# A change to a kernel

A Trainium2 kernel in Tile for eight cores. Each change is traced through the code before it is run; then its result is given, and at the end why.

## The inputs

From the reference program:

~~~python
D_MODEL = 1024
BATCH = 1
SEQ = 2048
DEPTH = 1
N_ATTN_HEADS = 4
ATTN_HEAD_DIM = 64
ATTN_V_DIM = 2 * ATTN_HEAD_DIM
ATTN_WIDTH = N_ATTN_HEADS * ATTN_V_DIM
LRU_WIDTH = D_MODEL - ATTN_WIDTH
LRU_BLOCKS = 8
LRU_BLOCK_DIM = LRU_WIDTH // LRU_BLOCKS
LRU_CONV_WIDTH = 4
LRU_CONV_LEFT = 2
LRU_C = 8.0
N_DIRECTIONS = 2
IN_WIDTH = 3 * ATTN_WIDTH + 2 * LRU_WIDTH
D_FF = 2816
FFN_CONV_WIDTH = 3
FFN_CONV_LEFT = (FFN_CONV_WIDTH - 1) // 2
Q_BLOCK = 128
NORM_EPS = 1e-6
kernel_name = "hymba_diffattn_rglru_convglu_encoder"
_drawn_inputs = setup_float32
def setup_float32(seed: int = 0) -> dict:
    key = jax.random.key(0)
    ks = jax.random.split(key, 24)
    f32 = jnp.float32
    def nrm(k, shape, scale):
        return jax.random.normal(k, shape, f32) * scale
    a0 = jax.random.uniform(ks[12], (DEPTH, N_DIRECTIONS, LRU_WIDTH), f32, 0.9, 0.999)
    s0 = a0 ** (1.0 / LRU_C)
    lru_lambda = jnp.log(s0) - jnp.log1p(-s0)
    return {
        "x": jax.random.normal(ks[0], (BATCH, SEQ, D_MODEL), f32),
        "attn_norm_g": 1.0 + nrm(ks[1], (DEPTH, D_MODEL), 0.02),
        "w_in": nrm(ks[2], (DEPTH, D_MODEL, IN_WIDTH), D_MODEL ** -0.5),
        "lambda_q1": nrm(ks[3], (DEPTH, ATTN_HEAD_DIM), 0.1),
        "lambda_k1": nrm(ks[4], (DEPTH, ATTN_HEAD_DIM), 0.1),
        "lambda_q2": nrm(ks[5], (DEPTH, ATTN_HEAD_DIM), 0.1),
        "lambda_k2": nrm(ks[6], (DEPTH, ATTN_HEAD_DIM), 0.1),
        "subln_g": 1.0 + nrm(ks[7], (DEPTH, ATTN_V_DIM), 0.02),
        "lru_conv_w": nrm(ks[8], (DEPTH, LRU_CONV_WIDTH, LRU_WIDTH), LRU_CONV_WIDTH ** -0.5),
        "lru_conv_b": nrm(ks[9], (DEPTH, LRU_WIDTH), 0.02),
        "lru_w_a": nrm(ks[10], (DEPTH, N_DIRECTIONS, LRU_BLOCKS, LRU_BLOCK_DIM, LRU_BLOCK_DIM), LRU_BLOCK_DIM ** -0.5),
        "lru_b_a": nrm(ks[11], (DEPTH, N_DIRECTIONS, LRU_WIDTH), 0.1),
        "lru_w_x": nrm(ks[13], (DEPTH, N_DIRECTIONS, LRU_BLOCKS, LRU_BLOCK_DIM, LRU_BLOCK_DIM), LRU_BLOCK_DIM ** -0.5),
        "lru_b_x": nrm(ks[14], (DEPTH, N_DIRECTIONS, LRU_WIDTH), 0.1),
        "lru_lambda": lru_lambda,
        "w_out": nrm(ks[15], (DEPTH, D_MODEL, D_MODEL), D_MODEL ** -0.5),
        "ffn_norm_g": 1.0 + nrm(ks[16], (DEPTH, D_MODEL), 0.02),
        "w_up": nrm(ks[17], (DEPTH, D_MODEL, 2 * D_FF), D_MODEL ** -0.5),
        "ffn_conv_w": nrm(ks[18], (DEPTH, FFN_CONV_WIDTH, 2 * D_FF), FFN_CONV_WIDTH ** -0.5),
        "ffn_conv_b": nrm(ks[19], (DEPTH, 2 * D_FF), 0.02),
        "w_down": nrm(ks[20], (DEPTH, D_FF, D_MODEL), D_FF ** -0.5),
        "final_norm_g": 1.0 + nrm(ks[21], (D_MODEL,), 0.02),
    }
def setup_float32(seed=0):
    import zlib
    import numpy as np
    out = dict(_drawn_inputs(seed))
    spreads = {}
    factors = {'lambda_q1': 3.932,
     'lambda_k1': 2.854,
     'lambda_q2': 8.0,
     'subln_g': 5.196,
     'lru_b_a': 5.804,
     'lru_b_x': 4.545,
     'ffn_norm_g': 4.282,
     'ffn_conv_b': 4.373,
     'final_norm_g': 2.746}
    for name, (base, spread) in spreads.items():
        noise = np.random.default_rng([zlib.crc32(name.encode()), seed]).standard_normal(out[name].shape)
        drawn = base * np.exp(spread * noise) if base else spread * noise
        out[name] = __import__('jax').numpy.asarray(drawn.astype(out[name].dtype))
    for name, factor in factors.items():
        out[name] = (out[name] * factor).astype(out[name].dtype)
    return out
def setup_inputs():
    return {k: jnp.asarray(v).astype(jnp.bfloat16) for k, v in setup_float32(0).items()}
~~~

## The kernel

This version passes the check below.

~~~python
import numpy as np
import ml_dtypes
import concourse.bass as bass
import concourse.tile as tile
from concourse.kernels.custom_comms.operand import get_peer_info
from concourse.libnrt import ArmIdentity
from concourse import mybir
BF = mybir.dt.bfloat16
F32 = mybir.dt.float32
AF = mybir.ActivationFunctionType
ALU = mybir.AluOpType
AX = mybir.AxisListType
GROUPS = [list(range(8))]
EPS = 1e-6
D = 1024
S = 2048
DFF = 2816
KB = 1024
def input_shard_spec():
    ch = ("core_a", "core_b", "hbm")
    return {
        "x": (None, ch, None),
        "lru_conv_w": (None, None, ch),
        "lru_conv_b": (None, ch),
        "lru_w_a": (None, None, ch, None, None),
        "lru_b_a": (None, None, ch),
        "lru_w_x": (None, None, ch, None, None),
        "lru_b_x": (None, None, ch),
        "lru_lambda": (None, None, ch),
    }
def _tables():
    bf = ml_dtypes.bfloat16
    t = np.arange(S)
    hi, lo = (t // 128) * 128.0, (t % 128) * 1.0
    one, zero = np.ones(S), np.zeros(S)
    aug = np.zeros((8, 3, 5, S), np.float32)
    corr = np.zeros((8, 128, 128), np.float32)
    sc = np.zeros((8, 4), np.float32)
    j = np.arange(128)[:, None]
    i = np.arange(128)[None, :]
    for r in range(8):
        c = 8.0 * 2.0 ** (-2 * (r // 2 + 1))
        aug[r, 0] = np.stack([-c * hi, -c * lo, one, one, zero])
        aug[r, 1] = -aug[r, 0]
        aug[r, 1, 2:4] = -1.0
        aug[r, 2] = np.stack([one, one, c * hi, c * lo, one])
        corr[r] = -2.0 * c * np.maximum(j - i, 0)
        sc[r] = [1.0 - r % 2, -(r % 2), 0.0 if r == 0 else 1.0, 0.0 if r == 7 else 1.0]
    return aug.astype(bf), corr.astype(bf), sc
def kernel(tc, ins, outs):
    nc = tc.nc
    with tc.tile_pool(name="sb", bufs=1) as sb, tc.tile_pool(
        name="ps", bufs=1, space=bass.MemoryType.PSUM
    ) as ps:
        ET = mybir.EngineType
        with tc.manual_schedule(engines={ET.PE, ET.Activation, ET.DVE, ET.Pool, ET.SP}):
            _body(tc, nc, ins, outs, sb, ps)
def _body(tc, nc, ins, outs, sb, ps):
    pe, act, dve, pool, sp = nc.tensor, nc.scalar, nc.vector, nc.gpsimd, nc.sync
    cnt = [0]
    def T(shape, dt, off, name):
        cnt[0] += 1
        n = f"{name}_{cnt[0]}"
        return sb.tile(shape, dt, offset=off, name=n, tag=n)
    def P(shape, bank, name, dt=F32):
        cnt[0] += 1
        n = f"{name}_{cnt[0]}"
        return ps.tile(shape, dt, offset=bank * 2048, name=n, tag=n)
    cur = [0]
    def C(shape, dt, name):
        size = int(np.prod(shape[1:])) * (2 if dt == BF else 4)
        size = (size + 31) // 32 * 32
        t = T(shape, dt, cur[0], name)
        cur[0] += size
        return t
    pid = nc.partition_id()
    aug_np, corr_np, sc_np = _tables()
    id_d = nc.inline_tensor(np.eye(128).astype(ml_dtypes.bfloat16), name="id_tab")
    aug_d = nc.inline_tensor(aug_np, name="aug_tab")
    sc_d = nc.inline_tensor(sc_np, name="sc_tab")
    ct_d = nc.inline_tensor(corr_np, name="corr_tab")
    rowmax_d = nc.dram_tensor("rowmax", [16, 128], BF)
    halo_d = nc.dram_tensor("halo_rows", [8, 2, D], BF)
    ident_t = C([128, 128], BF, "ident")
    corr_t = C([128, 128], BF, "corr")
    ident, corr = ident_t[:], corr_t[:]
    ident2t = C([128, 64], BF, "ident2t")
    eps = C([128, 2], F32, "eps")
    sct = C([128, 4], F32, "sct")
    gatt = C([128, 8], BF, "gatt")
    gatt32 = C([128, 8], F32, "gatt32")
    gffn = C([128, 8], BF, "gffn")
    gffn32 = C([128, 8], F32, "gffn32")
    gsub = C([128, 1], BF, "gsub")
    gsub32 = C([128, 1], F32, "gsub32")
    gfin = C([128, 512], BF, "gfin")
    cwr = C([44, 4, 128], BF, "cwr")
    cw32 = C([128, 4, 44], F32, "cw32")
    lpar = C([128, 8], BF, "lpar")
    lpar32 = C([128, 8], F32, "lpar32")
    kk = C([128, 6], F32, "kk")
    wga = C([128, 2, 64], BF, "wga")
    wgx = C([128, 2, 64], BF, "wgx")
    dg = C([128, 2, 128], BF, "dg")
    lq = C([128, 4, 64], BF, "lq")
    lp = C([128, 2, 64], F32, "lp")
    ls = C([128, 4], F32, "ls")
    fac = C([128, 1], F32, "fac")
    ssq = C([128, 4], F32, "ssq")
    mhalf = C([128, 4], F32, "mhalf")
    half = C([128, 1], F32, "half")
    rs = C([128, 16], F32, "rs")
    rso = C([128, 8], F32, "rso")
    fss = C([128, 8], F32, "fss")
    ones2 = C([128, 2], BF, "ones2")
    ones = C([128, 128], BF, "ones")
    nmx = C([128, 2], BF, "nmx")
    gd = C([1, 4], F32, "gd")
    flag = C([1, 1], mybir.dt.int32, "flag")
    mxb = C([128, 16, 2], F32, "mxb")
    mxr = C([128, 16], F32, "mxr")
    nmax = C([128, 16], BF, "nmax")
    nmaxT = C([16, 128], BF, "nmaxT")
    fin_ss = C([128, 8], F32, "fin_ss")
    hcol = C([128, 8, 2], BF, "hcol")
    O_WOUT = 9 * KB
    assert cur[0] <= O_WOUT, cur[0]
    O_WUP = O_WOUT + 16 * KB
    O_WDN = O_WUP + 88 * KB
    O_R = O_WDN + 44 * KB
    cur[0] = O_R
    rQ = C([128, 8, 512], BF, "rQ")
    QR = C([128, 8, 256], BF, "QR")
    V = C([128, 16, 129], BF, "V")
    O_PT = cur[0]
    cur[0] += 6 * KB
    oS = [C([128, 8, 128], BF, "oS") for _ in range(2)]
    O_CS = cur[0]
    cS = [C([128, 8, 128], BF, "cS") for _ in range(2)]
    yr = C([128, 4, 256], BF, "yr")
    O_YSD = cur[0]
    ysd = C([64, 8, 256], BF, "ysd")
    cur[0] += 64
    xm = C([128, 2, D], BF, "xm")
    O_X2 = cur[0]
    x2 = C([128, 2, D], F32, "x2")
    O_TMP = cur[0]
    rG = T([64, 8, 256], BF, O_X2, "rG")
    win = T([128, 8, 2560], BF, O_WUP, "win")
    o = O_WUP + 44 * KB
    hT = T([128, 8, 256], BF, o, "hT")
    xs = T([128, 2, D], BF, o + 4 * KB, "xs")
    junk = T([128, 2, D], BF, o + 8 * KB, "junk")
    sV = T([128, 8, 2, 129], BF, o + 12 * KB, "sV")
    o = O_WUP + 66 * KB
    sX = T([64, 8, 256], BF, o, "sX")
    sG = T([64, 8, 256], BF, o + 4 * KB, "sG")
    sQ = T([64, 8, 512], BF, o + 8 * KB, "sQ")
    x = ins["x"]
    w_in = ins["w_in"]
    act.dma_start(out=lpar[:, 7:8], in_=ins["lru_lambda"].rearrange("o d c -> (d c) o"))
    act.dma_start(out=ident, in_=id_d[:, :])
    for t in range(2):
        sp.dma_start(out=xm[:, t, :], in_=x[0, t * 128 : (t + 1) * 128, :])
    sp.dma_start(out=gatt[:], in_=ins["attn_norm_g"][0, :].rearrange("(k p) -> p k", p=128))
    def load_win(c0, n):
        sp.dma_start(
            out=win[:, :, c0 : c0 + n], in_=w_in[0, :, c0 : c0 + n].rearrange("(k p) c -> p k c", p=128)
        )
    for c0 in (1536, 1792, 2048, 2304):
        load_win(c0, 256)
    sp.dma_start(out=wga[0:64], in_=ins["lru_w_a"][0, :, 0].rearrange("d i j -> i d j"))
    sp.dma_start(out=wgx[64:128], in_=ins["lru_w_x"][0, :, 0].rearrange("d i j -> i d j"))
    for c0 in (0, 512):
        load_win(c0, 256)
    for i, nm in enumerate(("lambda_q1", "lambda_k1", "lambda_q2", "lambda_k2")):
        sp.dma_start(out=lq[:, i, :], in_=ins[nm][:, :].to_broadcast([128, 64]))
    for d in range(2):
        pool.dma_start(out=lpar[64 * d : 64 * d + 64, 0:4], in_=ins["lru_conv_w"][0].rearrange("t c -> c t"))
        pool.dma_start(out=lpar[64 * d : 64 * d + 64, 4:5], in_=ins["lru_conv_b"].rearrange("o c -> c o"))
    pool.dma_start(out=lpar[:, 5:6], in_=ins["lru_b_a"].rearrange("o d c -> (d c) o"))
    pool.dma_start(out=lpar[:, 6:7], in_=ins["lru_b_x"].rearrange("o d c -> (d c) o"))
    warm = T([128, 512], BF, O_TMP, "warm")
    dve.memset(warm[:], 0.0)
    dve.memset(eps[:, 0:1], EPS)
    dve.memset(mhalf[:], -0.5)
    dve.memset(half[:], 0.5)
    xr = T([128, S + 4], BF, O_WDN, "xr")
    dve.memset(xr[64:128, 0:1], 0.0)
    dve.memset(xr[64:128, S + 1 : S + 4], 0.0)
    dve.memset(rQ[64:128].bitcast(mybir.dt.uint32), 0)
    dve.memset(QR[64:128].bitcast(mybir.dt.uint32), 0)
    dve.memset(ones[:], 1.0)
    dve.memset(ones2[:], 0.0)
    dve.memset(ones2[0:64, 0:1], 1.0)
    dve.memset(ones2[64:128, 1:2], 1.0)
    def warmup(n, bank=7):
        pw = P([128, 512], bank, "pwarm")
        for _ in range(n):
            pe.matmul(pw[:], warm[:, 0:128], warm[:], start=True, stop=True)
    warmup(16)
    def rstd(ap, eps=EPS):
        if eps:
            pool.tensor_scalar(ap, ap, eps, None, ALU.add)
        pool.tensor_tensor(ap, ap, mhalf[:, 0 : ap.shape[1]], ALU.pow)
    act.activation(junk[:, 0, :], xm[:, 0, :], AF.Square, scale=D**-0.5, accum_out=ssq[:, 0:1])
    dve.tensor_tensor_reduce(
        junk[:, 1, :], xm[:, 1, :], xm[:, 1, :], 1.0 / D, EPS, ALU.mult, ALU.add, ssq[:, 1:2]
    )
    dve.tensor_copy(gatt32[:], gatt[:])
    rstd(ssq[:, 0:1])
    rstd(ssq[:, 1:2], 0.0)
    for t in range(2):
        dve.tensor_scalar(xs[:, t, :], xm[:, t, :], ssq[:, t : t + 1], None, ALU.mult)
    for t in range(2):
        tp = [P([128, 4, 128], 2 * t + e, "tp", BF) for e in range(2)]
        for e in range(2):
            for k in range(4):
                pe.transpose(tp[e][:, k, :], xs[:, t, (4 * e + k) * 128 : (4 * e + k + 1) * 128], ident)
        for k in range(4):
            for e in range(2):
                dst, g = hT[:, 4 * e + k, t * 128 : (t + 1) * 128], gatt32[:, 4 * e + k : 4 * e + k + 1]
                if e:
                    act.activation(dst, tp[e][:, k, :], AF.Copy, scale=g)
                else:
                    dve.tensor_scalar(dst, tp[e][:, k, :], g, None, ALU.mult)
    dve.tensor_copy(kk[:, 0:1], lpar[:, 7:8])
    act.activation(kk[:, 1:2], kk[:, 0:1], AF.Abs)
    act.activation(kk[:, 1:2], kk[:, 1:2], AF.Exp, scale=-1.0)
    act.activation(kk[:, 1:2], kk[:, 1:2], AF.Ln, bias=1.0)
    warmup(4)
    dve.memset(xr[0:64, 0:2], 0.0)
    dve.memset(xr[0:64, S + 2 : S + 4], 0.0)
    dve.memset(sV[:, :, :, 128:129], 1.0)
    dve.tensor_scalar(kk[:, 2:3], kk[:, 0:1], -1.0, 0.0, ALU.mult, ALU.max)
    dve.tensor_tensor(kk[:, 3:4], kk[:, 1:2], kk[:, 2:3], ALU.add)
    dve.tensor_scalar(kk[:, 4:5], kk[:, 3:4], -4.0, None, ALU.mult)
    dve.tensor_scalar(kk[:, 5:6], kk[:, 3:4], 4.0, None, ALU.mult)
    kneg, kpos = kk[:, 4:5], kk[:, 5:6]
    nbk = [0]
    def proj(c0, name):
        nbk[0] += 1
        pg = P([128, 256], 4 + nbk[0] % 4, name)
        for k in range(8):
            pe.matmul(pg[:], win[:, k, c0 : c0 + 128], hT[:, k, :], start=k == 0, stop=k == 7)
        return pg
    def proj_q(m):
        pg = proj(128 * m, "pq")
        for e in range(2):
            dve.tensor_copy(sQ[:, 2 * m + e, 0:256], pg[64 * e : 64 * e + 64, :])
    def proj_k(m):
        pg = proj(512 + 128 * m, "pk")
        for e in range(2):
            dst, src = sQ[:, 2 * m + e, 256:512], pg[64 * e : 64 * e + 64, :]
            if m == 3:
                dve.tensor_copy(dst, src)
            else:
                act.copy(dst, src)
    def proj_v(t, e, eng):
        pv = P([128, 2, 128], (0, 1, 6, 7)[2 * t + e], "pv")
        for k in range(8):
            pe.matmul(
                pv[:], hT[:, k, t * 128 : (t + 1) * 128], win[:, k, 1024 + 256 * e : 1280 + 256 * e],
                start=k == 0, stop=k == 7,
            )
        dst = sV[:, 4 * e : 4 * e + 4, t, 0:128].rearrange("p (i c) n -> p i c n", c=2)
        src = pv[:].rearrange("p i (o n) -> p i o n", o=1).to_broadcast([128, 2, 2, 128])
        if eng is act:
            act.copy(dst, src)
        else:
            dve.tensor_copy(dst, src)
    def alltoall(dst, src, pattern="R p S c -> S p R c", **kw):
        with tc.collective(replica_groups=GROUPS, shared_outs=[dst], sems=1) as cc:
            (recv,) = cc.sems
            cc.remote_dma_broadcast_einops(dst, src, remote_sem=recv, rearrange=pattern, **kw)
            cc.wait_inc(recv, 16, acquire=[dst])
    xcb = T([128, S], BF, O_WDN + 5 * KB, "xcb")
    th_i = T([128, S], BF, O_WDN + 17 * KB, "th_i")
    aa = T([128, S], F32, O_WDN + 21 * KB, "aa")
    tau = T([128, S], BF, O_WDN + 29 * KB, "tau")
    uu = T([128, S], BF, O_WDN + 33 * KB, "uu")
    hh = T([128, S], BF, O_WDN + 9 * KB, "hh")
    def conv(c):
        px = P([128, 512], (0, 1, 7, 4)[c], "px")
        for t in range(2):
            o = c * 512 + 2 * t
            pe.matmul(px[:], dg[:, t, :], xr[:, o : o + 512], start=t == 0, stop=t == 1)
        dve.tensor_scalar(xcb[:, c * 512 : c * 512 + 512], px[:], lpar32[:, 4:5], None, ALU.add)
    def half(t, p):
        return t[:, p * 1024 : (p + 1) * 1024]
    prs = [None, None]
    def gates(p):
        prr, pri = P([128, 2, 512], 2, "prr"), P([128, 2, 512], 0, "pri")
        for c in range(2):
            for h, (w, pr) in enumerate(((wga, prr), (wgx, pri))):
                hs = slice(64 * h, 64 * h + 64)
                o = (2 * p + c) * 512
                pe.matmul(
                    pr[:, c, :], w[hs].rearrange("i d j -> i (d j)"), xcb[hs, o : o + 512], start=True, stop=True,
                    tile_position=(64 * h, 0),
                )
        prs[p] = prr[:].rearrange("p c n -> p (c n)")
        act.activation(prs[p], prs[p], AF.Tanh, bias=lpar32[:, 5:6], scale=0.5)
        act.activation(
            half(th_i, p), pri[:].rearrange("p c n -> p (c n)"), AF.Tanh, bias=lpar32[:, 6:7], scale=0.5
        )
    def gates_exp(p):
        act.activation(half(aa, p), prs[p], AF.Exp, bias=kneg, scale=kneg)
        act.activation(half(tau, p), prs[p], AF.Tanh, bias=kpos, scale=kpos)
    def gates_sq(p, eng):
        eng.tensor_tensor(half(uu, p), half(aa, p), half(aa, p), ALU.mult)
    def gates_x(p):
        dve.scalar_tensor_tensor(half(th_i, p), half(th_i, p), 1.0, half(xcb, p), ALU.add, ALU.mult)
    def gates_c2(p):
        dve.scalar_tensor_tensor(half(tau, p), half(uu, p), 1.0, half(tau, p), ALU.add, ALU.mult)
    def lru_sqrt():
        act.activation(tau[:], tau[:], AF.Sqrt, scale=0.25)
    def lru_u():
        for p in range(2):
            dve.tensor_tensor(half(uu, p), half(tau, p), half(th_i, p), ALU.mult)
    for m in range(4):
        pg = proj(1536 + 128 * m, "pxr")
        dve.tensor_copy(sX[:, 2 * m, :], pg[0:64, :])
        act.copy(sX[:, 2 * m + 1, :], pg[64:128, :])
    alltoall(xr[0:64, 2 : S + 2].rearrange("p (R c) -> p R c", R=8), sX[:])
    for c0 in (256, 768):
        pool.tensor_copy(win[0:1, 0, c0 : c0 + 1], xr[0:1, 2:3])
        load_win(c0, 256)
    for m in range(4):
        pg = proj(2048 + 128 * m, "pgr")
        for e in range(2):
            act.activation(sG[:, 2 * m + e, :], pg[64 * e : 64 * e + 64, :], AF.Gelu_apprx_tanh)
        if m == 1:
            dve.tensor_copy(lpar32[:], lpar[:])
            dve.tensor_scalar(lpar32[:, 5:7], lpar32[:, 5:7], 0.5, None, ALU.mult)
            for h in range(2):
                hs = slice(64 * h, 64 * h + 64)
                dve.tensor_copy(ident2t[hs, :], ident[hs, hs])
                for d in range(2):
                    for t in range(2):
                        dve.tensor_scalar(
                            dg[hs, t, 64 * d : 64 * d + 64], ident[hs, hs], lpar32[hs, 2 * t + h : 2 * t + h + 1],
                            None, ALU.mult,
                        )
    dve.tensor_tensor(lp[:], lq[:, 0:4:2, :], lq[:, 1:4:2, :], ALU.mult)
    dve.tensor_reduce(ls[:, 0:2], lp[:], AX.X, ALU.add)
    act.activation(ls[:, 2:4], ls[:, 0:2], AF.Exp)
    dve.tensor_copy(xr[64:128, 1 : S + 1], xr[0:64, 2 : S + 2])
    alltoall(rG[:], sG[:])
    for c0 in (1024, 1280):
        pool.tensor_copy(win[0:1, 0, c0 : c0 + 1], rG[0:1, 0, 0:1])
        load_win(c0, 256)
    for c in range(4):
        conv(c)
    pool.dma_start(out=corr, in_=ct_d[bass.ds(pid, 1), :, :].rearrange("o p f -> p (o f)"))
    pool.dma_start(out=sct[:], in_=sc_d[bass.ds(pid, 1), :].to_broadcast([128, 4]))
    for t_, i in ((rQ[64:69, :, 0:256], 0), (QR[64:69, :, :], 1), (rQ[64:69, :, 256:512], 2)):
        pool.dma_start(
            out=t_, in_=aug_d[bass.ds(pid, 1), i, :, :].rearrange("o r (R t) -> (o r) R t", R=8)
        )
    gates(0)
    proj_q(0)
    proj_k(0)
    gates_exp(0)
    gates_sq(0, pool)
    proj_q(1)
    gates_x(0)
    proj_k(1)
    proj_q(2)
    gates(1)
    proj_k(2)
    gates_exp(1)
    gates_c2(0)
    proj_q(3)
    proj_k(3)
    alltoall(rQ[0:64], sQ[:])
    pool.tensor_copy(QR[0:64, :, :], rQ[0:64, :, 0:256])
    gates_sq(1, dve)
    gates_c2(1)
    proj_v(0, 0, act)
    proj_v(0, 1, dve)
    lru_sqrt()
    proj_v(1, 0, dve)
    proj_v(1, 1, dve)
    alltoall(V[:].rearrange("p (R t) c -> p R (t c)", R=8), sV[:].rearrange("p S t c -> p S (t c)"))
    sq = T([128, 4, 512], BF, O_CS, "sq")
    for h in range(2):
        qk = rQ[0:64, 4 * h : 4 * h + 4, :]
        dve.tensor_tensor(sq[64 * h : 64 * h + 64], qk, qk, ALU.mult)
    dve.tensor_tensor(ls[:, 0:1], ls[:, 2:3], ls[:, 3:4], ALU.subtract)
    dve.tensor_scalar(ls[:, 1:2], ls[:, 0:1], 0.2, None, ALU.add)
    dve.scalar_tensor_tensor(fac[:], ls[:, 1:2], sct[:, 1:2], sct[:, 0:1], ALU.mult, ALU.add)
    sp.dma_start(out=gffn[:], in_=ins["ffn_norm_g"][0, :].rearrange("(k p) -> p k", p=128))
    sp.dma_start(out=gsub[:], in_=ins["subln_g"].rearrange("o p -> p o"))
    for t in range(3):
        sp.dma_start(out=cwr[:, t, :], in_=ins["ffn_conv_w"][0, t, :].rearrange("(k p) -> k p", p=128))
    sp.dma_start(out=cwr[:, 3, :], in_=ins["ffn_conv_b"][0, :].rearrange("(k p) -> k p", p=128))
    for h in range(2):
        sp.dma_start(
            out=gfin[64 * h : 64 * h + 64, :],
            in_=ins["final_norm_g"][512 * h : 512 * h + 512].rearrange("(o n) -> o n", o=1).to_broadcast([64, 512]),
        )
    wout = T([128, 8, D], BF, O_WOUT, "wout")
    w_out = ins["w_out"]
    pool.tensor_copy(wout[0:1, 0, 0:1], V[0:1, 0, 0:1])
    for f in range(4):
        sp.dma_start(out=wout[:, f, :], in_=w_out[0, 128 * f : 128 * f + 128, :])
    for r in range(8):
        sp.dma_start(
            out=wout[16 * r : 16 * r + 16, 4:8, :],
            in_=w_out[0, 512 + 64 * r : 576 + 64 * r, :].rearrange("(f p) n -> p f n", p=16),
        )
    wup = [T([128, 2, 2 * DFF], BF, O_WUP + 22 * KB * q, "wup") for q in range(4)]
    wdn = [T([128, D], BF, O_WDN + 2 * KB * f, "wdn") for f in range(22)]
    def load_wup(i, after):
        k, h = i // 2, i % 2
        dst = wup[k // 2][:, k % 2, h * DFF : (h + 1) * DFF]
        pool.tensor_copy(dst[0:1, 0:1], after)
        sp.dma_start(out=dst, in_=ins["w_up"][0, k * 128 : k * 128 + 128, h * DFF : (h + 1) * DFF])
    def load_wdn(f, after):
        dst = wdn[f][:]
        pool.tensor_copy(dst[0:1, 0:1], after)
        sp.dma_start(out=dst, in_=ins["w_down"][0, f * 128 : f * 128 + 128, :])
    steps = [(par, hf, jp) for par in range(2) for hf in range(2) for jp in range(8)]
    pts, pos = {}, {}
    def scores(g, again=False, slot=None):
        par, hf, jp = steps[g]
        blocks = [par + 2 * (4 * hf + b) for b in range(4)]
        ts = slice(par * 128, par * 128 + 128)
        qv = [rQ[:, 4 * hf : 4 * hf + 4, ts], QR[:, 4 * hf : 4 * hf + 4, ts]]
        s = P([128, 2, 512], 4 * (1 - g % 2), "s")
        for jj in range(2):
            j = 2 * jp + jj
            kt = rQ[:, jp, 256 + jj * 128 : 384 + jj * 128]
            nr = sum(1 for b in blocks if b < j)
            dia = j in blocks
            if nr:
                pe.matmul(
                    s[:, jj, 0 : nr * 128], kt, qv[1][:, 0:nr, :], start=True, stop=True, skip_group_check=True
                )
            if nr < 4:
                pe.matmul(
                    s[:, jj, nr * 128 : 512], kt, qv[0][:, nr:4, :], start=True, stop=not dia,
                    skip_group_check=True,
                )
            if dia:
                pe.matmul(
                    s[:, jj, nr * 128 : nr * 128 + 128], ident, corr, start=False, stop=True,
                    skip_group_check=True,
                )
        if not again:
            i = g % 4 if slot is None else slot
            pts[g] = T([128, 2, 512], BF, O_PT + 2 * KB * i if i < 3 else O_WDN + 38 * KB, "pt")
        pt = pts[g]
        act.activation(pt[:], s[:], AF.Exp, scale=0.125)
    acc = T([128, 1024], F32, O_WDN + 40 * KB, "acc")
    accb = T([128, 1024], BF, O_CS + 2 * KB, "accb")
    sums = {}
    def pv(g):
        par, hf, jp = steps[g]
        q = g // 8
        if q not in pos:
            pos[q] = P([128, 512], 6 + q % 2, "po")
            if q == 0:
                sums[q] = P([128, 512], 3, "psum")
        for jj in range(2):
            pe.matmul(
                pos[q][:], V[:, 2 * jp + jj, 0:128], pts[g][:, jj, :], start=jp == 0 and jj == 0,
                stop=jp == 7 and jj == 1, skip_group_check=True,
            )
        if q == 0:
            for jj in range(2):
                pe.matmul(
                    sums[q][:], ones[:], pts[g][:, jj, :], start=jp == 0 and jj == 0, stop=jp == 7 and jj == 1,
                    skip_group_check=True,
                )
        elif jp:
            a = pts[g - 1][:].rearrange("p j n -> p (j n)") if jp == 1 else acc[:]
            b = pts[g][:].rearrange("p j n -> p (j n)")
            o = accb[:] if jp == 7 else acc[:]
            for eng, c0, c1 in ((dve, 0, SPLIT), (pool, SPLIT, 1024)):
                eng.tensor_tensor(o[:, c0:c1], a[:, c0:c1], b[:, c0:c1], ALU.add)
    SPLIT = 640
    def norm(q):
        par, hf = q // 2, q % 2
        if q:
            sums[q] = P([128, 512], 6 if q == 3 else 3, "psum")
            for jj in range(2):
                pe.matmul(
                    sums[q][:], ones[:], accb[:, jj * 512 : jj * 512 + 512], start=jj == 0, stop=jj == 1,
                    skip_group_check=True,
                )
        rc = T([128, 512], F32, O_TMP, "rc")
        dve.reciprocal(rc[:], sums[q][:])
        dst = oS[par][:, 4 * hf : 4 * hf + 4, :].rearrange("p c n -> p (c n)")
        dve.scalar_tensor_tensor(dst, rc[:], fac[:, 0:1], pos[q][:], ALU.mult, ALU.mult)
    WUP_STEPS = (0, 2, 3, 5, 6, 8, 9, 11, 17, 18, 20, 21, 23, 24, 26, 27)
    def attn(g0, g1, pre, fill):
        for g in range(g0, g1):
            if g + 1 < 32:
                scores(g + 1)
            if g in WUP_STEPS:
                load_wup(WUP_STEPS.index(g), pts[g][0:1, 0, 0:1])
            for fn in pre.get(g, ()):
                fn()
            pv(g)
            for fn in fill.get(g, ()):
                fn()
    def lru_scan(h):
        hs, order = slice(64 * h, 64 * h + 64), slice(None, None, -1 if h else 1)
        dve.tensor_tensor_scan(hh[hs, order], aa[hs, order], uu[hs, order], 0.0, ALU.mult, ALU.add)
    def lru_out(c):
        py = P([64, 2, 256], 2 + c % 2, "py")
        pe.matmul(py[:], ident2t[:], hh[:, c * 512 : (c + 1) * 512], start=True, stop=True)
        dve.tensor_tensor(
            ysd[:, 2 * c : 2 * c + 2, :], py[:], rG[:, 2 * c : 2 * c + 2, :], ALU.mult
        )
    def lru_send():
        alltoall(yr[:], ysd[:], "R (f p) S c -> S (R p) f c", sizes=dict(f=4))
    hfm = T([128, 8, 258], BF, O_YSD, "hfm")
    class Mix:
        def __init__(self, t):
            ob = O_WDN + 22 * KB + 7 * KB * t
            self.t = t
            self.od = T([128, 4, 128], BF, ob, "od")
            self.osq = T([128, 4, 128], BF, ob + KB, "osq")
            self.onT = T([128, 4, 128], BF, ob + 2 * KB, "onT")
            self.hs = T([128, D], BF, ob + 3 * KB, "hs")
            self.xq = T([128, D], BF, ob + 5 * KB, "xq")
        def a(self):
            t, od = self.t, self.od
            dve.tensor_tensor(od[:], cS[t][:, 0:8:2, :], cS[t][:, 1:8:2, :], ALU.add)
            if t == 0:
                dve.tensor_tensor(self.osq[:], od[:], od[:], ALU.mult)
            else:
                act.activation(self.osq[:], od[:], AF.Square)
        def a2(self):
            self.ro = rso[:, 4 * self.t : 4 * self.t + 4]
            pq = P([128, 4], 3, "pq4")
            for h in range(4):
                pe.matmul(
                    pq[:, h : h + 1], self.osq[:, h, :], ones[:, 0:1], start=True, stop=True, skip_group_check=True
                )
            dve.tensor_scalar(self.ro, pq[:], 1.0 / 128, EPS, ALU.mult, ALU.add)
            rstd(self.ro, 0.0)
        def b(self):
            for h in range(4):
                dve.tensor_scalar(self.osq[:, h, :], ident, self.ro[:, h : h + 1], None, ALU.mult)
        def b2(self):
            tq = P([128, 4, 128], 3, "tq")
            for h in range(4):
                pe.matmul(tq[:, h, :], ones[:], self.osq[:, h, :], start=True, stop=True, skip_group_check=True)
            dve.scalar_tensor_tensor(self.onT[:], self.od[:], gsub32[:, 0:1], tq[:], ALU.mult, ALU.mult)
        def c(self, i):
            t = self.t
            if i == 0:
                self.px2 = [P([128, 512], 2 + 4 * t + h, "px2") for h in range(2)]
            ts = slice(t * 128, (t + 1) * 128)
            h = i // 2
            for f in range(4 * (i % 2), 4 * (i % 2) + 4):
                lhs = yr[:, f, ts] if f < 4 else self.onT[:, f - 4, :]
                pe.matmul(
                    self.px2[h][:], lhs, wout[:, (f + 4) % 8, h * 512 : (h + 1) * 512], start=f == 0, stop=f == 7
                )
            if i % 2:
                hsl = slice(h * 512, (h + 1) * 512)
                dve.tensor_tensor(x2[:, t, hsl], self.px2[h][:], xm[:, t, hsl], ALU.add)
        def d(self):
            t = self.t
            self.ss = fss[:, t : t + 1]
            if t == 0:
                dve.tensor_tensor_reduce(
                    self.xq[:], x2[:, t, :], x2[:, t, :], 1.0 / D, EPS, ALU.mult, ALU.add, self.ss
                )
            else:
                act.activation(self.xq[:], x2[:, t, :], AF.Square, scale=D**-0.5, accum_out=self.ss)
            rstd(self.ss, EPS * t)
        def e(self):
            t, hs = self.t, self.hs
            if t == 0:
                dve.tensor_scalar(hs[:], x2[:, t, :], self.ss, None, ALU.mult)
            else:
                act.activation(hs[:], x2[:, t, :], AF.Copy, scale=self.ss)
        def f(self):
            tp = [P([128, 4, 128], 2 + e, "tpn", BF) for e in range(2)]
            for e in range(2):
                for k in range(4):
                    c = (4 * e + k) * 128
                    pe.transpose(tp[e][:, k, :], self.hs[:, c : c + 128], ident)
            for k in range(4):
                for e in range(2):
                    g, dst = gffn32[:, 4 * e + k : 4 * e + k + 1], hfm[:, 4 * e + k, 128 * self.t + 1 : 128 * self.t + 129]
                    if self.t and e:
                        act.activation(dst, tp[e][:, k, :], AF.Copy, scale=g)
                    else:
                        dve.tensor_scalar(dst, tp[e][:, k, :], g, None, ALU.mult)
    def ffn_params():
        pc = P([128, 4, 44], 3, "pc", BF)
        for i in range(4):
            pe.transpose(pc[:, i, :], cwr[:, i, :], ident[0:44, 0:44])
        dve.tensor_copy(cw32[:], pc[:])
        dve.tensor_copy(gffn32[:], gffn[:])
        dve.tensor_scalar(gsub32[:], gsub[:], 0.8, None, ALU.mult)
    def norms():
        pn = P([128, 16, 2], 2, "pn")
        for i in range(16):
            blk = sq[:, i // 4, (i % 4) * 128 : (i % 4) * 128 + 128]
            pe.matmul(pn[:, i, :], blk, ones2[:], start=True, stop=True, skip_group_check=True)
        pv4 = pn[:].rearrange("p (R s t) h -> p s R t h", s=2, t=2)
        for i in range(2):
            dve.tensor_reduce(nmx[:, i : i + 1], pv4[:, i], AX.XYZ, ALU.max)
    def bound():
        pm = P([1, 2, 128], 2, "pm")
        for i in range(2):
            pe.matmul(pm[:, i, :], nmx[:, i : i + 1], ident, start=True, stop=True, skip_group_check=True)
        dve.tensor_reduce(gd[:, 0:2], pm[:], AX.X, ALU.max)
        dve.tensor_tensor(gd[:, 2:3], gd[:, 0:1], gd[:, 1:2], ALU.mult)
        dve.tensor_scalar(flag[:], gd[:, 2:3], (60.0 * 8.0) ** 2, None, ALU.is_gt)
    def guard(g1):
        unsafe = nc.values_load(flag[:], min_val=0, max_val=1)
        with tc.If(unsafe > 0):
            for B in range(16):
                R, ts = B // 2, slice((B % 2) * 128, (B % 2) * 128 + 128)
                prs2 = [P([128, 2, 512], 4 * h, "prow") for h in range(2)]
                pr = [prs2[b // 2][:, b % 2, :] for b in range(4)]
                for b in range(4):
                    n = min(max(B + 1 - 4 * b, 0), 4)
                    for q, j0, j1 in ((rQ, 4 * b, 4 * b + n), (QR, 4 * b + n, 4 * b + 4)):
                        if j1 > j0:
                            spans = []
                            while j0 < j1:
                                e = j0 + 1 if j0 % 2 or j1 - j0 == 1 else j1 - (j1 - j0) % 2
                                spans.append((j0, e))
                                j0 = e
                            for k0, k1 in spans:
                                kt = (
                                    rQ[:, k0 // 2 : k1 // 2, 256:512]
                                    if k1 - k0 > 1
                                    else rQ[:, k0 // 2, 256 + (k0 % 2) * 128 : 384 + (k0 % 2) * 128]
                                )
                                dia = k0 <= B < k1
                                pe.matmul(
                                    pr[b][:, (k0 - 4 * b) * 128 : (k1 - 4 * b) * 128], q[:, R, ts], kt,
                                    start=True, stop=not dia, skip_group_check=True,
                                )
                                if dia:
                                    o = (B - 4 * b) * 128
                                    pe.matmul(
                                        pr[b][:, o : o + 128], corr, ident, start=False, stop=True,
                                        skip_group_check=True,
                                    )
                for h in range(2):
                    dve.tensor_reduce(mxb[:, B, h : h + 1], prs2[h][:], AX.XY, ALU.max)
            dve.tensor_reduce(mxr[:], mxb[:], AX.X, ALU.max)
            dve.tensor_scalar(nmax[:], mxr[:], -1.0, None, ALU.mult)
            pT = P([16, 128], 0, "pT", BF)
            pe.transpose(pT[:], nmax[:], ident)
            dve.tensor_copy(nmaxT[:], pT[:])
            pool.dma_start(out=rowmax_d[:, :], in_=nmaxT[:])
            for row in (rQ[68:69, :, 0:256], QR[68:69, :, :]):
                pool.dma_start(out=row, in_=rowmax_d[:, :].rearrange("(o R a) q -> o R (a q)", o=1, a=2))
            for g in range(g1):
                scores(g, slot=(g1 + 1 + g % 2) % 4)
                pv(g)
            scores(g1, again=True)
    scores(0)
    m0, m1 = Mix(0), Mix(1)
    pre = {8: [lambda: norm(0)], 16: [lambda: norm(1), lambda: alltoall(cS[0][:], oS[0][:])], 24: [lambda: norm(2)],
           30: [m0.f]}
    fill = {0: [norms, lambda: gates_x(1)], 1: [bound], 2: [lambda: guard(3), lru_u, lambda: lru_scan(0), lambda: lru_scan(1)],
            10: [lambda: lru_out(0), lambda: lru_out(1)], 11: [lambda: lru_out(2), lambda: lru_out(3)], 12: [lru_send],
            13: [ffn_params], 20: [m0.a], 21: [m0.a2], 22: [m0.b, lambda: m0.c(0)], 23: [m0.b2],
            24: [lambda: m0.c(1)], 25: [lambda: m0.c(2)], 26: [lambda: m0.c(3)], 27: [m0.d], 28: [m0.e]}
    attn(0, 32, pre, fill)
    norm(3)
    alltoall(cS[1][:], oS[1][:])
    act.activation(fss[:, 6:7], eps[:, 0:1], AF.Gelu_apprx_tanh)
    NE = 18
    gt = T([128, 22, 256], BF, O_R, "gt")
    hf2 = T([128, 8, 134], BF, O_R + 43 * KB // 2, "hf2")
    nfb = [0]
    def up(f0, f1, src, dsts, fill):
        n = src.shape[2]
        m = n - 2
        wide = n > 256
        prev = None
        def finish(f, ac, gl):
            act.activation(gl[:, 0:m], ac[:, 0, 0:m], AF.Gelu_apprx_tanh)
            for (a, b), o in dsts:
                pool.tensor_tensor(gt[:, f, o : o + b - a], gl[:, a:b], ac[:, 1, a:b], ALU.mult)
        for f in range(f0, f1):
            nfb[0] += 1
            i = nfb[0] % 4
            if wide:
                pu = [P([128, n], (0, 4, 6, 2)[i] + h, "pu") for h in range(2)]
            else:
                pb = P([128, 2, n], (0, 1, 4, 5)[i], "pu")
                pu = [pb[:, h, :] for h in range(2)]
            ac = T([128, 2, 256], F32, O_R + 11 * KB + 2560 * i, "ac")
            gl = T([128, 256], BF, O_R + 13 * KB + 2560 * i, "gl")
            fis = (f, f + 22)
            for half, fi in enumerate(fis):
                for k in range(8):
                    pe.matmul(
                        pu[half][:, 0:n], wup[k // 2][:, k % 2, fi * 128 : (fi + 1) * 128], src[:, k, :],
                        start=k == 0, stop=k == 7,
                    )
            for half, fi in enumerate(fis):
                act.activation(
                    ac[:, half, 0:m], pu[half][:, 1 : m + 1], AF.Identity,
                    bias=cw32[:, 3, fi : fi + 1], scale=cw32[:, 1, fi : fi + 1],
                )
            for tap in (0, 2):
                for half, fi in enumerate(fis):
                    dve.scalar_tensor_tensor(
                        ac[:, half, 0:m], pu[half][:, tap : tap + m], cw32[:, tap, fi : fi + 1], ac[:, half, 0:m],
                        ALU.mult, ALU.add,
                    )
            if prev:
                finish(*prev)
            prev = (f, ac, gl)
            for fn in fill.get(f, ()):
                fn()
        finish(*prev)
    def halo():
        with tc.collective(replica_groups=GROUPS, shared_outs=[halo_d[:, :, :]], sems=2) as cc:
            for i, src in enumerate((m0.hs[0:1, :], m1.hs[127:128, :])):
                cc.remote_dma_broadcast_einops(
                    halo_d[:, i, :], src, remote_sem=cc.sems[i], repeat="R p c -> S (R p) c"
                )
                cc.wait_inc(cc.sems[i], 16, acquire=[halo_d[:, i, :]])
        with nc.allow_non_contiguous_dma(reason="halo"):
            for i, off in ((0, 7), (1, 1)):
                sp.dma_start(
                    out=hcol[:, :, i],
                    in_=halo_d[bass.ds((pid + off) % 8, 1), 1 - i, :].rearrange("o (k p) -> p (o k)", p=128),
                )
    def halo_in():
        for i, col in ((0, 0), (1, 257)):
            dve.scalar_tensor_tensor(
                hfm[:, :, col], hcol[:, :, i], sct[:, 2 + i : 3 + i], gffn32[:], ALU.mult, ALU.mult
            )
    def wd(f0, f1):
        def run():
            for f in range(f0, f1):
                load_wdn(f, hfm[0:1, 0, 257:258] if f >= 11 else cS[1][0:1, 0, 0:1])
        return run
    up(0, NE, hfm[:, :, 1:129], [((0, 126), 1)],
       {1: [lambda: m1.c(0)], 2: [lambda: m1.c(2)], 3: [m1.a], 4: [m1.a2], 5: [m1.b, wd(0, 3)], 6: [m1.b2, wd(3, 6)],
        8: [lambda: m1.c(1), lambda: m1.c(3)], 9: [m1.d, wd(6, 11)], 10: [m1.e, halo], 12: [m1.f], 14: [halo_in]})
    pool.tensor_copy(hf2[:, :, 0:3], hfm[:, :, 0:3])
    pool.tensor_copy(hf2[:, :, 3:134], hfm[:, :, 127:258])
    up(NE, 22, hfm, [((0, 256), 0)], {NE: [wd(11, 22)]})
    up(0, NE, hf2, [((3, 132), 127), ((0, 1), 0)], {})
    by_logical = {}
    for k in range(128):
        a = ArmIdentity(k, n=128)
        by_logical[a.logical] = a.pa
    def route(logical):
        info = get_peer_info(by_logical[logical], by_logical[logical - logical % 8])
        return info.peer_pid, info.peer_routing_id, info.peer_dma_mask
    TILES = ((1, 0), (1, 1), (0, 0), (0, 1))
    ev = [T([128, 8, 512], BF, O_WUP + (24 + 8 * i) * KB, "ev") for i in range(4)]
    x2s = [T([128, 512], F32, O_R + (24 + 2 * i) * KB, "x2s") for i in range(4)]
    for i, (t, q) in enumerate(TILES):
        for h in range(2):
            sp.dma_start(
                out=x2s[i][64 * h : 64 * h + 64, :], in_=x2[64 * q : 64 * q + 64, t, 512 * h : 512 * h + 512]
            )
    pair = T([128, 2, 64], F32, O_TMP, "pair")
    for h in range(2):
        dve.tensor_copy(pair[:, h, :], ident2t[:])
    with tc.collective(replica_groups=GROUPS, shared_outs=[e[:] for e in ev], sems=8) as cc:
        cc.wait_entry_barrier(synchronizes=[])
        def finish(i):
            t, q = TILES[i]
            last = i == 3
            xg, fin, fs = parts[i]
            pss = P([128, 1], (0, 4, 1, 5)[i], "pss")
            pe.matmul(pss[:], pair[:].rearrange("p h m -> p (h m)"), fs[:, 0:1], start=True, stop=True)
            dve.tensor_scalar(fs[:, 1:2], pss[:], EPS, None, ALU.add)
            rstd(fs[:, 1:2], 0.0)
            dve.tensor_scalar(fin[:], xg[:], fs[:, 1:2], None, ALU.mult)
            rows = outs[0][0].rearrange("(r t q p) (h n) -> t q h p r n", r=8, t=2, q=2, h=2)[t][q]
            queues = (sp, act) if last else (sp, sp)
            engines = [mybir.EngineType.Pool, mybir.EngineType.SP] + [mybir.EngineType.Activation] * last
            for arm in tc.SwitchCoreId(engines, n=128):
                r = arm.logical % 8
                if r:
                    to, chip, mask = route(arm.logical)
                    cc.remote_dma(
                        ev[i][:, r, :], fin[:], remote_sem=cc.sems[2 * i + r // 4], pid=to, routing_id=chip,
                        dma_engine_mask=mask,
                    )
                    continue
                for h in range(2):
                    queues[h].dma_start(out=rows[h, :, 0, :], in_=fin[64 * h : 64 * h + 64, :])
                for w, (r0, r1) in enumerate(((1, 4), (4, 8))):
                    got = sum(route(arm.logical + k)[2].bit_count() for k in range(r0, r1))
                    cc.wait_inc(cc.sems[2 * i + w], got, acquire=[ev[i][:, r0:r1, :]])
                    for h in range(2):
                        queues[h].dma_start(out=rows[h, :, r0:r1, :], in_=ev[i][64 * h : 64 * h + 64, r0:r1, :])
        parts = []
        for i, (t, q) in enumerate(TILES):
            pd = P([128, 512], (6, 7, 2, 3)[i], "pd")
            o = O_WUP + 6 * KB * i
            xo = T([128, 512], F32, o, "xo")
            xg = T([128, 512], F32, o + 2 * KB, "xg")
            fin = T([128, 512], BF, o + 4 * KB, "fin")
            jk = T([128, 512], BF, o + 5 * KB, "jk")
            fs = fin_ss[:, 2 * i : 2 * i + 2]
            g0 = 128 * t + 64 * q
            for f in range(22):
                for h in range(2):
                    pe.matmul(
                        pd[64 * h : 64 * h + 64, :], gt[:, f, g0 : g0 + 64], wdn[f][:, 512 * h : 512 * h + 512],
                        start=f == 0, stop=f == 21, tile_position=(0, 64 * h), skip_group_check=True,
                    )
                if f == 9 and i:
                    finish(i - 1)
            dve.tensor_tensor(xo[:], pd[:], x2s[i][:], ALU.add)
            act.activation(jk[:], xo[:], AF.Square, scale=D**-0.5, accum_out=fs[:, 0:1])
            dve.tensor_tensor(xg[:], xo[:], gfin[:], ALU.mult)
            parts.append((xg, fin, fs))
        finish(3)
~~~

## The check

Each version is built for the chip and then run in the instruction-level simulator with its race detector on. The run must end, and the outputs must be finite and agree with the reference within bounds. A version can fail by a data race, a semaphore race, a deadlock, NaN or inf, wrong values, a read of memory that it has not written, or a refusal by the build. The simulator fills memory that was never written with NaN and refuses most reads of bytes that still belong to an earlier tile. Tile gives a tile its slot at its first write; tiles of one tag take their slots in the order in which the code first writes them, while other ready work may be reordered; a deadlock over slots is found when the kernel is built.

## Change 1, to the kernel above

~~~diff
--- before.py
+++ after.py
@@ -490,10 +490,8 @@
                     sums[q][:], ones[:], accb[:, jj * 512 : jj * 512 + 512], start=jj == 0, stop=jj == 1,
                     skip_group_check=True,
                 )
-        rc = T([128, 512], F32, O_TMP, "rc")
-        dve.reciprocal(rc[:], sums[q][:])
         dst = oS[par][:, 4 * hf : 4 * hf + 4, :].rearrange("p c n -> p (c n)")
-        dve.scalar_tensor_tensor(dst, rc[:], fac[:, 0:1], pos[q][:], ALU.mult, ALU.mult)
+        dve.scalar_tensor_tensor(dst, pos[q][:], fac[:, 0:1], sums[q][:], ALU.mult, ALU.divide)
     WUP_STEPS = (0, 2, 3, 5, 6, 8, 9, 11, 17, 18, 20, 21, 23, 24, 26, 27)
     def attn(g0, g1, pre, fill):
         for g in range(g0, g1):
~~~

### Trace

1. The diff has one hunk, in `norm(q)`.
 - It removes `rc = T([128, 512], F32, O_TMP, "rc")`, an SBUF tile of 2048 bytes per partition.
 - It removes `dve.reciprocal(rc[:], sums[q][:])`.
 - It rewrites the final `scalar_tensor_tensor`: in0 goes from `rc` to `pos[q][:]`, in1 from `pos[q]` to `sums[q][:]`, and the second op from mult to `ALU.divide`. The scalar `fac[:, 0:1]` and `dst` are unchanged.
 - No semaphore, pool or index line changes.

2. The intended arithmetic: the old form gives (1/sums)·fac·pos and the new one (pos·fac)/sums. These agree apart from rounding, with the divisor in the right position. `sums` is a sum of exponentials over all keys, so the true divisor is positive. Algebra alone raises no fault.

3. Shapes: `dst` is `oS[par][:, 4*hf : 4*hf+4, :]` flattened to [128, 512] bf16 in SBUF. `pos[q]` and `sums[q]` are [128, 512] F32, 2048 bytes, one bank each. All start at partition 0, so no quadrant differs. The bf16 output goes to SBUF, so the 4-byte rule for PSUM writes is not met here.

4. Banks by trip.
 - q=0: `pos[0]` in bank 6, `sums[0]` in bank 3 from `pv(0)`, accumulated through g=7.
 - q=1: `pos[1]` in bank 7, `sums[1]` in bank 3.
 - q=2: `pos[2]` in bank 6, `sums[2]` in bank 3.
 - q=3: `pos[3]` in bank 7, `sums[3]` in bank 6 (`6 if q == 3 else 3`).
 The two operands never share a bank. Bank 6 at q=3 was `pos[2]`, last read by `norm(2)` in `pre[24]`, well before `norm(3)`, and Tile tracks that release. Could the longer hold on bank 3 race with a later tile such as `py`, `pq4` or `tq`? They are separate tiles on the same bank with tracked accesses, and the new read is recorded like the old one. No race appears.

5. The removed tile: `rc` sat at `O_TMP`, where `warm` came before and `pair` comes after. Does a wait go missing with it? `pair` is written by `dve.tensor_copy` after the FFN; its predecessor at those bytes becomes `warm`, whose readers are the early `warmup` matmuls. Nobody else reads `rc`. The removal closes.

6. Same-engine dependency: the reciprocal-to-multiply read-after-write on DVE vanishes. The new instruction depends on PE writes to both banks and on `fac`, written long before by DVE under tracked dependencies. Ordering is sound.

7. Operand legality: `P(...)` allocates from `ps`, opened with `space=bass.MemoryType.PSUM`, so both `pos[q]` and `sums[q]` are tensor inputs in PSUM to a single VectorE instruction. Is that allowed? The Trainium skill's PSUM page limits a VectorE instruction to one tensor input from PSUM; with two, trn2 takes the second as zeros without raising an error. The exemption for pointer scalars covers only `fac`, which lies in SBUF anyway, and the match-pair exemption does not cover this opcode.

8. Does any other line of the kernel already use two PSUM tensor inputs? `b2` takes `self.od` (SBUF) with `tq`; `lru_out` takes `py` with `rG` (SBUF); `c` takes `px2` with `xm`; `up` takes `pu` with `ac` (SBUF); the last add takes `pd` with `x2s`. Each has exactly one PSUM tensor. The old `norm` used the SBUF copy `rc` to stay within the rule. The new line is the first to break it.

9. Consequence if the instruction were let through with the chip's behaviour: in1 is zero, so pos·fac/0 gives inf, or NaN where pos·fac is zero, in every element of `oS`. That would go through the all-to-all into `cS`, `od` and the norm. All four calls, q=0 to 3, build the same illegal form unconditionally, the first from `pre[8]`.

10. Forecast: the deciding fault is the two-PSUM operand pair, certain on every schedule. A rule on operand placement is met when the instruction is built or checked, before any value exists; the runner-up is the inf of step 9, if the instruction is accepted. The printed lines do not show the builder's check. Banks and removal are otherwise clean. A refusal by the build is the likeliest first failure.

Verdict before the run: the build refuses it (chance of passing: 9 in 100).

### Result

The version was refused by the build.

~~~text
AssertionError: scalar_tensor_tensor: in0 and in1 cannot both be in PSUM; an instruction reads at most one non-scalar input from PSUM (copy one to SBUF first)
~~~

## Why change 1 failed

Another version passed the same check. Against the failing version (the hunks that bear on the fault; 7 others are left out):

~~~diff
--- before.py
+++ after.py
@@ -453,45 +453,38 @@
             pts[g] = T([128, 2, 512], BF, O_PT + 2 * KB * i if i < 3 else O_WDN + 38 * KB, "pt")
         pt = pts[g]
         act.activation(pt[:], s[:], AF.Exp, scale=0.125)
-    acc = T([128, 1024], F32, O_WDN + 40 * KB, "acc")
-    accb = T([128, 1024], BF, O_CS + 2 * KB, "accb")
-    sums = {}
+    sums, rc, dia = {}, T([128, 4], F32, O_TMP + KB, "rc"), T([128, 4, 128], BF, O_TMP, "dia")
     def pv(g):
         par, hf, jp = steps[g]
         q = g // 8
         if q not in pos:
             pos[q] = P([128, 512], 6 + q % 2, "po")
-            if q == 0:
-                sums[q] = P([128, 512], 3, "psum")
+            sums[q] = P([128, 4], 3, "psum")
         for jj in range(2):
             pe.matmul(
                 pos[q][:], V[:, 2 * jp + jj, 0:128], pts[g][:, jj, :], start=jp == 0 and jj == 0,
                 stop=jp == 7 and jj == 1, skip_group_check=True,
             )
-        if q == 0:
-            for jj in range(2):
+        for jj in range(2):
+            for c in range(4):
                 pe.matmul(
-                    sums[q][:], ones[:], pts[g][:, jj, :], start=jp == 0 and jj == 0, stop=jp == 7 and jj == 1,
-                    skip_group_check=True,
-                )
-        elif jp:
-            a = pts[g - 1][:].rearrange("p j n -> p (j n)") if jp == 1 else acc[:]
-            b = pts[g][:].rearrange("p j n -> p (j n)")
-            o = accb[:] if jp == 7 else acc[:]
-            for eng, c0, c1 in ((dve, 0, SPLIT), (pool, SPLIT, 1024)):
-                eng.tensor_tensor(o[:, c0:c1], a[:, c0:c1], b[:, c0:c1], ALU.add)
-    SPLIT = 640
+                    sums[q][:, c : c + 1], pts[g][:, jj, c * 128 : c * 128 + 128], ones[:, 0:1],
+                    start=jp == 0 and jj == 0 and c == 0, stop=jp == 7 and jj == 1, skip_group_check=True,
+                )
+        if jp == 7:
+            dve.reciprocal(rc[:], sums[q][:])
+            dve.tensor_scalar(rc[:], rc[:], fac[:, 0:1], None, ALU.mult)
+            for c in range(4):
+                dve.tensor_scalar(dia[:, c, :], ident, rc[:, c : c + 1], None, ALU.mult)
     def norm(q):
         par, hf = q // 2, q % 2
-        if q:
-            sums[q] = P([128, 512], 6 if q == 3 else 3, "psum")
-            for jj in range(2):
-                pe.matmul(
-                    sums[q][:], ones[:], accb[:, jj * 512 : jj * 512 + 512], start=jj == 0, stop=jj == 1,
-                    skip_group_check=True,
-                )
+        rb = P([128, 4, 128], 2, "rb")
+        for c in range(4):
+            pe.matmul(rb[:, c, :], ones[:], dia[:, c, :], start=True, stop=True, skip_group_check=True)
+        rbs = T([128, 4, 128], F32, O_WDN + 40 * KB, "rbs")
+        act.copy(rbs[:], rb[:])
         dst = oS[par][:, 4 * hf : 4 * hf + 4, :].rearrange("p c n -> p (c n)")
-        dve.scalar_tensor_tensor(dst, pos[q][:], fac[:, 0:1], sums[q][:], ALU.mult, ALU.divide)
+        dve.tensor_tensor(dst, pos[q][:], rbs[:].rearrange("p c n -> p (c n)"), ALU.mult)
     WUP_STEPS = (0, 2, 3, 5, 6, 8, 9, 11, 17, 18, 20, 21, 23, 24, 26, 27)
     def attn(g0, g1, pre, fill):
         for g in range(g0, g1):
~~~

The failing line is `dve.scalar_tensor_tensor(dst, pos[q][:], fac[:, 0:1], sums[q][:], ALU.mult, ALU.divide)`. `pos[q]` and `sums[q]` both come from `P(...)`, which allocates in `ps`, the pool opened with `space=bass.MemoryType.PSUM`. The instruction therefore takes two non-scalar inputs from PSUM. The build's assertion names exactly this: in0 and in1 cannot both be in PSUM. It fires while the instruction is being built, at the first call of `norm`, before any value or schedule exists.

The deciding rule stands in the message and also on the Trainium skill's PSUM page, which allows a VectorE instruction one tensor input from PSUM.

Before the change, `dve.reciprocal(rc[:], sums[q][:])` wrote the reciprocal of the denominator into SBUF, so the following multiply read only `pos[q]` from PSUM.

The repair cures the fault. `norm` now builds `rb` in PSUM by matmuls, copies it with `act.copy(rbs[:], rb[:])` into the SBUF tile `rbs`, and `dve.tensor_tensor(dst, pos[q][:], rbs[:]..., ALU.mult)` has a single PSUM tensor input. Its new `dve.reciprocal(rc[:], sums[q][:])` in `pv` also reads one. The move of the row sums to [128, 4] accompanies this; the rule itself needs only the SBUF copy.

On a chip. The build refuses this version, so no program exists and nothing reaches a chip.

The trace in hindsight. Step 7 decided it: both operands were followed to the PSUM pool and met the one-tensor limit, with the `fac` scalar excluded correctly. Step 10 placed the refusal at build time, which the message confirms.

Step 8 holds: in the listed calls `tq`, `py`, `px2`, `pu` and `pd` each meet an SBUF partner. Step 5 is wrong in one detail: the copies into `pair` stand after the `up` calls but before the `pd` matmuls of the down-projection, so not "after the FFN"; its conclusion does not depend on this.

Step 10 left open whether the builder checks the rule, since the printed lines do not show it; the assertion settles that. Step 9's inf or NaN was conditional on acceptance and is not run. The passing version has no such pair in `norm`.

To carry over. When a change removes an SBUF intermediate between PSUM results and a VectorE instruction, look up the memory space of both tensor inputs: at most one non-scalar input may be in PSUM.
